# A change to a kernel

A Trainium2 kernel in Tile. Each change is traced through the code before it is run; then its result is given, and at the end why.

## The inputs

From the reference program:

~~~python
D_MODEL = 1024
BATCH = 1
SEQ = 256
DEPTH = 2
EPS = 1e-6
HEAD_DIM = 64
ATTN_Q_HEADS = 8
ATTN_KV_HEADS = 2
ATTN_GROUP = ATTN_Q_HEADS // ATTN_KV_HEADS
ATTN_WIDTH = ATTN_Q_HEADS * HEAD_DIM
KV_WIDTH = ATTN_KV_HEADS * HEAD_DIM
WINDOW = 128
ATTN_BLOCK = WINDOW
ROPE_THETA = 10000.0
SSM_HEADS = 8
SSM_HEAD_DIM = 64
SSM_WIDTH = SSM_HEADS * SSM_HEAD_DIM
SSM_GROUPS = 2
SSM_HEADS_PER_GROUP = SSM_HEADS // SSM_GROUPS
SSM_STATE = 128
CONV_WIDTH = 4
CONV_CH = SSM_WIDTH + 2 * SSM_GROUPS * SSM_STATE
CHUNK = 128
MIX_WIDTH = ATTN_WIDTH + SSM_WIDTH
IN_WIDTH = ATTN_WIDTH + 2 * KV_WIDTH + SSM_WIDTH + CONV_CH + SSM_HEADS
IN_SPLITS = [ATTN_WIDTH,
             ATTN_WIDTH + KV_WIDTH,
             ATTN_WIDTH + 2 * KV_WIDTH,
             ATTN_WIDTH + 2 * KV_WIDTH + SSM_WIDTH,
             ATTN_WIDTH + 2 * KV_WIDTH + SSM_WIDTH + CONV_CH]
FFN_DIM = 2816
N_EXPERTS = 8
TOP_K = 2
EXPERT_DIM = 3584
MOE_BLOCK = 256
N_DENSE = (DEPTH + 1) // 2
~~~

The reference program's inputs, by name, type and shape:

~~~text
x: float32 [1, 256, 1024]
c: float32 [1, 1024]
positions: int32 [1, 256]
ada_w: float32 [2, 1024, 6144]
ada_b: float32 [2, 6144]
norm_mix_g: float32 [2, 1024]
norm_ffn_g: float32 [2, 1024]
w_in: float32 [2, 1024, 2312]
w_out: float32 [2, 1024, 1024]
attn_sinks: float32 [2, 8]
conv_w: float32 [2, 4, 1024]
conv_b: float32 [2, 1024]
dt_bias: float32 [2, 8]
a_log: float32 [2, 8]
d_skip: float32 [2, 8]
ssm_norm_g: float32 [2, 512]
ffn_w_gate: float32 [1, 1024, 2816]
ffn_w_up: float32 [1, 1024, 2816]
ffn_w_down: float32 [1, 2816, 1024]
router_w: float32 [1, 1024, 8]
moe_w_gate: float32 [1, 8, 1024, 3584]
moe_w_up: float32 [1, 8, 1024, 3584]
moe_w_down: float32 [1, 8, 3584, 1024]
final_norm_g: float32 [1024]
~~~

## The kernel

This version passes the check below. Parts that the changes do not touch are left out, as marked.

~~~python
import numpy as np
from contextlib import ExitStack
import concourse.bass as bass
import concourse.tile as tile
from concourse import mybir
F32 = mybir.dt.float32
F32R = mybir.dt.float32r
I32 = mybir.dt.int32
U32 = mybir.dt.uint32
AF = mybir.ActivationFunctionType
OP = mybir.AluOpType
AX = mybir.AxisListType
P = 128
D = 1024
KT = D // P
T = 256
DEPTH = 2
EPS = 1e-6
IN_W = 2312
FFN = 2816
NE = 8
ED = 3584
CAP = P
NEG = -1.0e30
RAW = 2080
RAW_BUFS = 8
SPLIT_BUFS = 5
LOOK = 4
TWO_PI = [6.28125, 0.0019340515136718750, 1.25590001e-06, 1.15e-12]
def two_pi_parts():
    left = 2.0 * np.pi
    parts = []
    for bits in (9, 11, 11):
        e = np.floor(np.log2(left))
        q = 2.0 ** (e - bits + 1)
        v = np.floor(left / q) * q
        parts.append(float(v))
        left -= v
    parts.append(float(np.float32(left)))
    return parts
class Weight:
    def __init__(self, parts, nk, width):
        self.parts, self.half, self.width = parts, nk // 2, width
    def _at(self, which, k):
        t = self.parts[k // self.half][which]
        o = (k % self.half) * self.width
        return t[:, o:o + self.width]
    def hi(self, k, a=0, b=None):
        return self._at(0, k)[:, a:b]
    def lo(self, k, a=0, b=None):
        return self._at(1, k)[:, a:b]
class Stream:
    def __init__(self, nc, raw_pool, split_pool, units):
        self.nc, self.raw_pool, self.split_pool, self.units = nc, raw_pool, split_pool, units
        self.loaded = 0
        self.consumed = 0
        self.done = [False] * len(units)
        self.tiles = {}
        self.parts = {}
# ... lines 60 to 65 left out
    def pump(self):
        while self.consumed < len(self.units) and self.done[self.consumed]:
            self.consumed += 1
        while self.loaded < len(self.units) and self.loaded < self.consumed + RAW_BUFS:
            u = self.units[self.loaded]
            t = self.raw_pool.tile([P, RAW], F32, name="raw")
# ... lines 72 to 79 left out
    def _split(self):
        if self.split_unit is None:
            j = self.split_to
            while j < len(self.units) and self.units[j]["kind"] != "w":
                j += 1
            if j >= self.loaded:
                return False
            self.split_unit, self.split_half = j, 0
            self.parts[j] = []
# ... lines 89 to 92 left out
        hi = self.split_pool.tile([P, RAW // 2], F32R, name="hi")
        lo = self.split_pool.tile([P, RAW // 2], F32R, name="lo")
        nc.scalar.activation(hi[:, :h], t[:, a:a + h], AF.Copy)
        nc.vector.tensor_tensor(lo[:, :h], t[:, a:a + h], hi[:, :h].bitcast(F32), op=OP.subtract)
        self.parts[j].append((hi, lo))
        self.split_half += 1
        self.split_count += 1
# ... lines 100 to 103 left out
    def prime(self, n=LOOK):
        while self.split_count < self.used_count + n and self._split():
            pass
    def take_cols(self, tag):
        parts = self.take(tag, 2).parts
        return [[[parts[n][i][:, k * 512:(k + 1) * 512] for i in range(2)] for k in range(2)] for n in range(2)]
    def take(self, tag, nk):
        j = self.next
        u = self.units[j]
        assert u["kind"] == "w" and u["tag"] == tag, (u["tag"], tag)
        self.next += 1
        while j not in self.parts or len(self.parts[j]) < 2:
            assert self._split()
        return Weight(self.parts.pop(j), nk, u["n"] // nk)
    def used(self):
        self.used_count += 1
        self.prime()
    def take_raw(self, tag):
        j = self.next
        u = self.units[j]
        assert u["kind"] == "raw" and u["tag"] == tag, (u["tag"], tag)
        self.next += 1
        return j, self.tiles[j]
    def release(self, j):
        self.done[j] = True
        self.pump()
def trunk(ctx, tc, x, c, positions, ada_w, ada_b, norm_mix_g, norm_ffn_g, w_in, w_out, attn_sinks,
          conv_w, conv_b, dt_bias, a_log, d_skip, ssm_norm_g, ffn_w_gate, ffn_w_up, ffn_w_down,
          router_w, moe_w_gate, moe_w_up, moe_w_down, final_norm_g, inv_freq, out, dbg=None):
    nc = tc.nc
    V, A, G, PE = nc.vector, nc.scalar, nc.gpsimd, nc.tensor
    const = ctx.enter_context(tc.tile_pool(name="const", bufs=1))
    raw_pool = ctx.enter_context(tc.tile_pool(name="raws", bufs=RAW_BUFS))
    split_pool = ctx.enter_context(tc.tile_pool(name="splits", bufs=SPLIT_BUFS))
    act = ctx.enter_context(tc.tile_pool(name="act", bufs=1))
    psum = ctx.enter_context(tc.tile_pool(name="psum", bufs=1, space=bass.MemoryType.PSUM))
    def ps(tag):
        return psum.tile([P, 512], F32, name="ps_" + tag, tag=tag, bufs={"w": 3, "m": 3, "d": 1, "a": 1}[tag])
    def bcast_rows(src, n, off=0):
        return bass.AP(tensor=src.tensor, offset=src.offset + off, ap=[[0, P], [1, n]])
    units = []
    def add_w(tag, loads, n):
        units.append(dict(kind="w", tag=tag, loads=loads, n=n))
    def add_cols(tag, w2d, c0, width):
        for kh in range(2):
            src = w2d[kh * 512:(kh + 1) * 512, c0:c0 + width].rearrange("(k p) f -> p k f", p=P)
            add_w(tag, [(0, 4 * width, src)], 4 * width)
    def add_rows(tag, w2d, r0, nrow):
        src = w2d[r0:r0 + nrow * P, :].rearrange("(k p) f -> p k f", p=P)
        add_w(tag, [(0, nrow * D, src)], nrow * D)
    def add_ada(l, g, k):
        units.append(dict(kind="raw", tag=("ada", l, g, k), n=2048,
                          loads=[(0, 2048, ada_w[l, k * P:(k + 1) * P, g * 2048:(g + 1) * 2048])]))
    WIN = [("bc", 1792, 520), ("x", 1280, 512), ("q", 0, 512), ("kv", 512, 256), ("z0", 768, 256), ("z1", 1024, 256)]
    def win_units(l):
        out_ = []
        for tag, c0, width in WIN:
            if width == 256:
                src = w_in[l, :, c0:c0 + width].rearrange("(k p) f -> p k f", p=P)
                out_.append(lambda s=src, t=tag: add_w((t, l), [(0, 8 * 256, s)], 8 * 256))
            else:
                for kh in range(2):
                    src = w_in[l, kh * 512:(kh + 1) * 512, c0:c0 + width].rearrange("(k p) f -> p k f", p=P)
                    out_.append(lambda s=src, t=tag, w=width: add_w((t, l), [(0, 4 * w, s)], 4 * w))
        return out_
    FCH = [(i * 512, min(512, FFN - i * 512)) for i in range((FFN + 511) // 512)]
    def ffn_units():
        out_ = []
        for ci, (c0, w) in enumerate(FCH):
            for half in range(0, w, 256):
                for wt, tag in ((ffn_w_gate[0], "g"), (ffn_w_up[0], "u")):
                    src = wt[:, c0 + half:c0 + half + 256].rearrange("(k p) f -> p k f", p=P)
                    out_.append(lambda s=src, t=tag: add_w((t, "ffn"), [(0, 2048, s)], 2048))
                src = ffn_w_down[0, c0 + half:c0 + half + 256, :].rearrange("(k p) f -> p k f", p=P)
                out_.append(lambda s=src: add_w(("d", "ffn"), [(0, 2048, s)], 2048))
        return out_
    def add_ada_half(l, part, k2):
        src = ada_w[l, k2 * 2 * P:(k2 + 1) * 2 * P, 4096 + part * D:4096 + (part + 1) * D].rearrange("(k p) f -> p k f", p=P)
        units.append(dict(kind="raw", tag=("adah", l, part, k2), n=2048, loads=[(0, 2048, src)]))
    WO_ORDER = (2, 3, 0, 1)
    def wo_units(l):
        for kp in WO_ORDER:
            add_rows(("wo", l), w_out[l], kp * 256, 2)
# ... lines 187 to 209 left out
    def add_down(e, ch):
        for hf in range(2):
            r0 = ch * 512 + hf * 256
            if (e, ch, hf) == (NE - 1, 6, 1):
                src = moe_w_down[0, e, r0:r0 + 256, :].rearrange("(k p) f -> p k f", p=P)
                add_w(("d", e), [(n * D, (n + 1) * D, src[:, :, n * 512:(n + 1) * 512]) for n in range(2)], 2048)
            else:
                add_rows(("d", e), moe_w_down[0, e], r0, 2)
    pend_d = None
    for e in range(NE):
        for ch in range(7):
            for wt, tag in ((moe_w_gate, "g"), (moe_w_up, "u")):
                add_cols((tag, e), wt[0, e], ch * 512, 512)
            if pend_d is not None:
                add_down(*pend_d)
            pend_d = (e, ch)
    add_down(*pend_d)
    S = Stream(nc, raw_pool, split_pool, units)
    xtok = act.tile([P, 2, D], F32, name="xtok", tag="A8")
    for b in range(2):
        nc.sync.dma_start(xtok[:, b, :], x[0, b * P:(b + 1) * P, :])
    rows1 = act.tile([P, P], F32, name="rows1", tag="sq", bufs=3)
    rows2 = act.tile([P, P], F32, name="rows2", tag="sq", bufs=3)
# ... lines 233 to 243 left out
    small = const.tile([P, 4, DEPTH * 8], F32)
# ... lines 245 to 247 left out
    pos_i = const.tile([P, 2], I32)
    nc.scalar.dma_start(pos_i, bass.AP(tensor=positions.tensor, offset=positions.offset, ap=[[1, P], [P, 2]]))
    ifr = const.tile([P, 32], F32)
    nc.scalar.dma_start(ifr, bcast_rows(inv_freq, 32))
    rw = const.tile([P, KT, NE], F32)
    nc.scalar.dma_start(rw, router_w[0].rearrange("(k p) e -> p k e", p=P))
    jp = const.tile([P, P], F32)
    G.iota(jp, pattern=[[1, P]], base=0, channel_multiplier=-1, allow_small_or_imprecise_dtypes=True)
    iota_t = const.tile([P, T], F32)
    G.iota(iota_t, pattern=[[1, T]], base=0, channel_multiplier=0, allow_small_or_imprecise_dtypes=True)
    ident = const.tile([P, P], F32)
    V.tensor_scalar(ident, jp, 0.0, None, op0=OP.is_equal)
    tri = const.tile([P, P], F32)
    V.tensor_scalar(tri, jp, 0.0, None, op0=OP.is_ge)
    before = const.tile([P, P], F32)
    V.tensor_scalar(before, jp, 0.0, None, op0=OP.is_gt)
    BF = mybir.dt.bfloat16
    amask2 = const.tile([P, 2, T], BF)
    amask4 = const.tile([P, 4, P], BF)
    dmask4 = const.tile([P, 4, P], BF)
    identb = const.tile([P, P], BF)
# ... lines 269 to 271 left out
    for i in range(4):
        V.tensor_scalar(amask4[:, i, :], jp, 0.0, NEG, op0=OP.is_gt, op1=OP.mult)
        V.tensor_scalar(dmask4[:, i, :], jp, 0.0, NEG, op0=OP.is_lt, op1=OP.mult)
    V.tensor_copy(identb, ident)
    ones = const.tile([P, P], F32)
    V.memset(ones, 1.0)
    sel4 = const.tile([P, 1], F32)
    V.memset(sel4, 1.0 / 32.0)
    tok1 = const.tile([P, 2], F32)
    G.iota(tok1, pattern=[[P, 2]], base=1, channel_multiplier=1, allow_small_or_imprecise_dtypes=True)
    vt = const.tile([P, P], F32)
    p = ps("w")
    PE.transpose(p[:, 0:P], rows1, ident)
    PE.transpose(p[:, P:P + 104], rows2[0:104, :], ident[0:104, 0:104])
    V.tensor_copy(vt, p[:, 0:P])
    adab = const.tile([P, 96], F32)
    V.tensor_copy(adab, p[:, P + 8:P + 104])
    aneg = const.tile([P, DEPTH * 8], F32)
    A.activation(aneg, alog_bc, AF.Exp)
    V.tensor_scalar(aneg, aneg, -1.0, None, op0=OP.mult)
    ct = const.tile([P, KT], F32)
    A.activation(ct, p[:, P:P + 8], AF.Silu)
    xT = const.tile([P, KT, T], F32)
    for b in range(2):
        for h in range(2):
            p = ps("w")
            for k in range(4):
                PE.transpose(p[:, k * P:(k + 1) * P], xtok[:, b, (4 * h + k) * P:(4 * h + k + 1) * P], ident)
            V.tensor_copy(xT[:, 4 * h:4 * h + 4, b * P:(b + 1) * P], p.rearrange("p (k t) -> p k t", k=4))
    cs2 = const.tile([P, 2, 2, 64], F32)
    posf = const.tile([P, 2], F32)
    V.tensor_copy(posf, pos_i)
    tp = two_pi_parts()
    ang = act.tile([P, 2, 32], F32, name="ang", tag="t1a")
    for b in range(2):
        V.tensor_scalar(ang[:, b, :], ifr, posf[:, b:b + 1], None, op0=OP.mult)
    for w_ in range(2):
        kk = act.tile([P, 2, 32], F32, name="kk", tag="t1b")
        quarter = 0.25 if w_ == 0 else 0.0
        MAGIC = 12582912.0
        V.tensor_scalar(kk, ang, 1.0 / (2.0 * np.pi), quarter, op0=OP.mult, op1=OP.add)
        V.tensor_scalar(kk, kk, MAGIC, -MAGIC, op0=OP.add, op1=OP.add)
        r = act.tile([P, 2, 32], F32, name="rr", tag="t1c")
# ... lines 315 to 320 left out
        if w_ == 0:
            A.activation(cs2[:, 0, :, 0:32], r, AF.Sin)
            V.tensor_copy(cs2[:, 0, :, 32:64], cs2[:, 0, :, 0:32])
        else:
            A.activation(cs2[:, 1, :, 32:64], r, AF.Sin)
            V.tensor_scalar(cs2[:, 1, :, 0:32], cs2[:, 1, :, 32:64], -1.0, None, op0=OP.mult)
    modT = [const.tile([P, 48], F32, name=f"modT{l}") for l in range(DEPTH)]
    ada_ps = {}
    def ada_step(l, g, k):
        j, t = S.take_raw(("ada", l, g, k))
        if k == 0:
            ada_ps[0] = ps("a")
        p = ada_ps[0]
        for i in range(4):
            PE.matmul(p[32 * i:32 * i + 32, :], ct[:, k:k + 1].to_broadcast([P, 32]), t[:, i * 512:(i + 1) * 512],
                      start=(k == 0), stop=(k == KT - 1))
        S.release(j)
        if k == KT - 1:
            ada_out(l, g, p)
    ada_acc = {}
    def ada_late(l, g, k):
        j, t = S.take_raw(("ada", l, g, k))
        if k == 0:
            ada_acc[g] = act.tile([P, 2048], F32, name="adacc", tag=("A8", "B8", "xbc")[g])
            V.tensor_scalar(ada_acc[g], t[:, 0:2048], ct[:, 0:1], None, op0=OP.mult)
        else:
            V.scalar_tensor_tensor(ada_acc[g], t[:, 0:2048], ct[:, k:k + 1], ada_acc[g], op0=OP.mult, op1=OP.add)
        S.release(j)
# ... lines 349 to 353 left out
    def ada_out(l, g, p):
        r = act.tile([P, 512], F32, name="adar", tag="adar")
        A.activation(r, p, AF.Copy)
        p2 = ps("a")
        for i in range(4):
            PE.transpose(p2[:, i * P:(i + 1) * P], r[:, i * P:(i + 1) * P], ident)
        pv = p2.rearrange("p (j c) -> p c j", j=4)[:, 0:P:32, :]
        V.tensor_tensor(modT[l][:, g * 16:(g + 1) * 16].rearrange("p (c j) -> p c j", c=4), pv,
                        adab[:, l * 48 + g * 16:l * 48 + (g + 1) * 16].rearrange("p (c j) -> p c j", c=4), op=OP.add)
    def ada_half(l, part, k2):
# ... lines 364 to 374 left out
        if k2 == 3:
            r = act.tile([P, 512], F32, name="adar", tag="adar")
# ... lines 377 to 385 left out
    def mod(l, i):
        return modT[l][:, i * 8:(i + 1) * 8]
    def rsqrt(ss, scale, n, tag):
        v = act.tile([P, 2 * n], F32, name="rs_v", tag="rs_v")
        vh = v[:, n:2 * n]
        ti = act.tile([P, n], I32, name="rs_i", tag="rs_i")
        y = act.tile([P, n], I32, name="rs_y" + tag, tag="rs_y" + tag)
        t = act.tile([P, n], F32, name="rs_t", tag="rs_t")
# ... lines 394 to 403 left out
    class Norm:
        def __init__(self):
            self.p = None
        def add(self, k):
            if self.p is None:
                self.p = ps("m")
            sq = act.tile([P, T], F32, name="sq", tag="sq", bufs=3)
            A.activation(sq, xT[:, k, :], AF.Square)
            i = k % 4
            PE.matmul(self.p[32 * i:32 * i + 32, 0:T], ones[:, 0:32], sq, start=(k < 4), stop=(k >= 4))
        def rstd(self):
            part = act.tile([P, T], F32, name="npart", tag="kT")
            A.activation(part, self.p[:, 0:T], AF.Copy)
            p2 = ps("m")
            for b in range(2):
                PE.matmul(p2[:, b:b + 1], part[:, b * P:(b + 1) * P], sel4, start=True, stop=True)
            return rsqrt(p2[:, 0:2], 1.0 / D, 2, "n")
        def rstd_bc(self):
            y = self.rstd()
            p3 = ps("m")
            for b in range(2):
                PE.matmul(p3[:, b * P:(b + 1) * P], y[:, b:b + 1].to_broadcast([P, P]), ident, start=True, stop=True)
            return p3[:, 0:T]
    def make_amp(l, which):
        amp = act.tile([P, KT], F32, name="amp", tag="amp", bufs=2)
        g = vt[:, col["nmg" if which == 0 else "nfg"] + l * 8:][:, 0:8]
        V.scalar_tensor_tensor(amp, mod(l, 3 * which + 1), 1.0, g, op0=OP.add, op1=OP.mult)
        return amp
    def modulate(norm, l, which, amp):
        r = norm.rstd_bc()
        hi = act.tile([P, KT, T], F32R, name="act_hi", tag="act_hi")
        lo = act.tile([P, KT, T], F32R, name="act_lo", tag="act_lo")
        sh = mod(l, 3 * which)
        for k in range(KT):
            t = act.tile([P, T], F32, name="nt", tag="sq", bufs=3)
            V.scalar_tensor_tensor(t, xT[:, k, :], amp[:, k:k + 1], r, op0=OP.mult, op1=OP.mult)
            A.activation(hi[:, k, :], t, AF.Identity, bias=sh[:, k:k + 1])
            V.scalar_tensor_tensor(lo[:, k, :], t, sh[:, k:k + 1], hi[:, k, :].bitcast(F32), op0=OP.add, op1=OP.subtract)
        return hi, lo
    def mm3(o_, s_hi, s_lo, m_hi, m_lo, start, stop):
        PE.matmul(o_, s_hi, m_hi, start=start, stop=False, skip_group_check=True)
        PE.matmul(o_, s_hi, m_lo, start=False, stop=False, skip_group_check=True)
        PE.matmul(o_, s_lo, m_hi, start=False, stop=stop, skip_group_check=True)
    chains = []
    def spawn(gen):
        chains.append([gen, 0])
    def tick(n=1):
        for _ in range(n):
            for ch in list(chains):
                if ch[1] > 0:
                    ch[1] -= 1
                    continue
                try:
                    w_ = next(ch[0])
                    ch[1] = (w_ or 1) - 1
                except StopIteration:
                    chains.remove(ch)
    def drain():
        while chains:
            tick()
# ... lines 464 to 503 left out
    def hv(t):
        return t.rearrange("p (h d) -> p h d", h=8)
    def per_head(t):
        return t[:, :, None].to_broadcast([P, 8, 64])
    def mixer(l, h):
        xbc = act.tile([P, 8, T], F32, name="xbc", tag="xbc")
        zy = act.tile([P, 2, 2, 512], F32, name="zy", tag="B8")
        zs, yv = zy[:, 0], zy[:, 1]
        xx = act.tile([P, 2, 2, 512], F32, name="xx", tag="A8")
        xs, xd = xx[:, 0], xx[:, 1]
        mix = xs.rearrange("p b (a t) -> p (b a) t", t=T)
        vtok = act.tile([P, 2, P], F32, name="vtok", tag="vtok")
        kr = act.tile([P, 2, P], F32, name="kr", tag="kr")
        qT = xbc[:, 0:4, :]
        hcols = slice(l * 8, (l + 1) * 8)
        dv = act.tile([P, 6, 16], F32, name="dv", tag="dv")
        dta = act.tile([P, 16], F32, name="dta", tag="dta")
        acs = act.tile([P, 16], F32, name="acs", tag="acs")
        nacs = act.tile([P, 16], F32, name="nacs", tag="nacs")
        eac = act.tile([P, 16], F32, name="eac", tag="eac")
        dtr = act.tile([8, T], F32, name="dtr", tag="kT")
        late = {}
        cbm = act.tile([P, 4, P], F32, name="cbm", tag="cbm")
        btok = act.tile([P, 2, P], F32, name="btok", tag="btok")
        gs = act.tile([P, 2, 2], F32, name="gs", tag="gs")
        hp = act.tile([P, 512], F32, name="hp", tag="hp")
        dt = dv[:, 5, :]
        def rope(src, nh, b, dst):
            n = nh * 64
            m1 = act.tile([P, 512], F32, name="rm1", tag="rm", bufs=2)
            m2 = act.tile([P, 512], F32, name="rm2", tag="rm", bufs=2)
# ... lines 535 to 549 left out
        def k_chain(bs):
            for b in range(2):
                rope(bs[b][:, 0:P], 2, b, kr[:, b, :])
                A.activation(vtok[:, b, :], bs[b][:, P:2 * P], AF.Copy)
            yield 1
            p = ps("m")
            for b in range(2):
                PE.transpose(p[:, b * P:(b + 1) * P], kr[:, b, :], ident)
            yield 1
            late["kT"] = act.tile([P, T], F32, name="kT", tag="kT")
            A.activation(late["kT"], p[:, 0:T], AF.Copy)
            ready.add("k")
        def attn_unit(n, g, hf):
# ... lines 563 to 565 left out
            sm = act.tile([P, 512], F32, name="sm", tag="sm", bufs=4)
# ... lines 567 to 576 left out
            st = act.tile([P, 4, 4], F32, name="st", tag="st", bufs=3)
# ... lines 578 to 601 left out
            pt = act.tile([P, nb, nh, P], F32, name="pt", tag="pt", bufs=2)
# ... lines 603 to 614 left out
        def q_chain(bsq):
            qrs = {}
            for b in (1, 0):
                qrs[b] = act.tile([P, 512], F32, name="qr", tag="qr", bufs=2)
# ... lines 619 to 633 left out
        def mix_chain(g):
            yield from wait_for("win", *(("attn",) + u for u in units_a if u[1] == g))
            mhi, mlo = mixed
            i = 2 * g
            A.activation(mhi[:, i:i + 2, :], mix[:, i:i + 2, :], AF.Copy)
            V.tensor_tensor(mlo[:, i:i + 2, :], mix[:, i:i + 2, :], mhi[:, i:i + 2, :].bitcast(F32), op=OP.subtract)
            ready.add(("mix", g))
        def conv(b0, b1, base):
            for i in range(4):
                src = (b0, b1)[i // 2][:, (i % 2) * T:(i % 2 + 1) * T]
                ci = base + i
                cw = [vt[:, col["cw"] + (l * 4 + j) * 8 + ci:][:, 0:1] for j in range(4)]
                cb = vt[:, col["cb"] + l * 8 + ci:][:, 0:1]
                acc = xbc[:, ci, :]
                A.activation(acc, src, AF.Identity, scale=cw[3], bias=cb)
                for s_ in (1, 2, 3):
                    V.scalar_tensor_tensor(acc[:, s_:], src[:, :T - s_], cw[3 - s_], acc[:, s_:], op0=OP.mult, op1=OP.add)
                yield 1
            A.activation(xbc[:, base:base + 4, :], xbc[:, base:base + 4, :], AF.Silu)
# ... lines 653 to 655 left out
        def wait_for(*keys):
            while not all(k in ready for k in keys):
                yield 1
# ... lines 659 to 713 left out
        def decay(ch, g):
# ... lines 715 to 721 left out
            mt = act.tile([P, 4, P], F32, name="mt", tag="mt" if ch == 0 else "sm", bufs=2 if ch == 0 else 4)
# ... lines 723 to 733 left out
        def x_chain(b0, b1):
# ... lines 735 to 737 left out
            xdd = act.tile([P, 512], F32, name="xdd", tag="xdd")
            for b in range(2):
                p = ps("m")
                for i in range(4):
                    PE.transpose(p[:, i * P:(i + 1) * P], xbc[:, i, b * P:(b + 1) * P], ident)
                yield 1
                V.tensor_tensor(hv(xd[:, b, :]), hv(p), per_head(dt[:, b * 8:(b + 1) * 8]), op=OP.mult)
# ... lines 745 to 756 left out
            for ch in range(2):
                y = yv[:, ch, :]
                yield from wait_for(("decay", ch, 0), ("decay", ch, 1))
                yd = ps("m")
                for hh in range(8):
                    PE.matmul(yd[:, hh * 64:(hh + 1) * 64], mts[ch, hh // 4][:, hh % 4, :], xd[:, ch, hh * 64:(hh + 1) * 64],
                              start=True, stop=True)
                if ch == 1:
# ... lines 765 to 770 left out
                if ch == 1:
                    t_ = act.tile([P, 512], F32, name="yo", tag="rm", bufs=2)
# ... lines 773 to 775 left out
        def ssm_out(g):
# ... lines 777 to 780 left out
            for ch in range(2):
                j_ = act.tile([P, 256], F32, name="gj", tag="gj")
# ... lines 783 to 790 left out
            for i in range(2):
                for ch in range(2):
                    o_ = i * T + ch * P
                    PE.transpose(p_[:, o_:o_ + P], yg[:, ch, i * P:(i + 1) * P], ident)
            yield from wait_for("win")
            yield 1
# ... lines 797 to 805 left out
        spawn(bc_chain(*feat_tile(l, h, "bc", 520, True)))
        spawn(x_chain(*feat_tile(l, h, "x", 512, False)[:2]))
        spawn(q_chain(tok_tile(l, h, "q", 512)))
        spawn(k_chain(tok_tile(l, h, "kv", 256)))
# ... lines 810 to 817 left out
        mhi = act.tile([P, KT, T], F32R, name="mx_hi", tag="act_hi")
        mlo = act.tile([P, KT, T], F32R, name="mx_lo", tag="act_lo")
# ... lines 820 to 822 left out
    def out_proj(l, m, norm, route=None):
        mhi, mlo, ready = m
        banks = [ps("w"), ps("w"), ps("w"), ps("d")]
        for n, kp in enumerate(WO_ORDER):
            while (("mix", kp) if kp < 2 else ("ssm", kp - 2)) not in ready:
                tick()
            w = S.take(("wo", l), 2)
            if n == 3 and route:
                route.prepare()
            for k in range(2):
                kk_ = 2 * kp + k
                last = n == 3 and k == 1
                for m_ in range(8):
                    b = banks[m_ // 2][:, (m_ % 2) * T:(m_ % 2 + 1) * T]
                    mm3(b, w.hi(k, m_ * P, (m_ + 1) * P), w.lo(k, m_ * P, (m_ + 1) * P), mhi[:, kk_, :], mlo[:, kk_, :],
                        n == 0 and k == 0 and m_ % 2 == 0, last)
                    if last:
                        V.scalar_tensor_tensor(xT[:, m_, :], b, mod(l, 2)[:, m_:m_ + 1], xT[:, m_, :], op0=OP.mult, op1=OP.add)
                        norm.add(m_)
                        if route:
# ... lines 843 to 846 left out
                tick()
        assert not chains
    def ffn(h, fill):
        hi, lo = h
# ... lines 851 to 854 left out
        def filler():
            count[0] += 1
            for _ in range(ada_at[count[0] - 1]):
                fill.pop(0)()
        def proj(tag, i):
            b = ps("m")
            w = S.take((tag, "ffn"), 8)
            for hf in range(2):
                for m_ in range(2):
                    for k in range(4 * hf, 4 * hf + 4):
                        mm3(b[:, m_ * T:(m_ + 1) * T], w.hi(k, m_ * P, (m_ + 1) * P), w.lo(k, m_ * P, (m_ + 1) * P),
                            hi[:, k, :], lo[:, k, :], k == 0 and m_ == 0, k == KT - 1)
                S.used()
            filler()
            return b
        def down(i, hh, hl):
            w = S.take(("d", "ffn"), 2)
            for k in range(2):
                for m_ in range(8):
                    mm3(dn[m_ // 2][:, (m_ % 2) * T:(m_ % 2 + 1) * T], w.hi(k, m_ * P, (m_ + 1) * P),
                        w.lo(k, m_ * P, (m_ + 1) * P), hh[:, k, :], hl[:, k, :],
                        i == 0 and k == 0 and m_ % 2 == 0, i == nh - 1 and k == 1)
                S.used()
            filler()
        for i in range(nh):
            g = proj("g", i)
            u = proj("u", i)
            sg = act.tile([P, 512], F32, name="sg", tag="rm", bufs=2)
            A.activation(sg, g, AF.Silu)
            V.tensor_tensor(sg, sg, u, op=OP.mult)
            hh = act.tile([P, 2, T], F32R, name="hh", tag="mt", bufs=2)
            hl = act.tile([P, 2, T], F32R, name="hl", tag="pt", bufs=2)
            sgv = sg.rearrange("p (a b) -> p a b", a=2)
            A.activation(hh, sgv, AF.Copy)
            V.tensor_tensor(hl, sgv, hh.bitcast(F32), op=OP.subtract)
            down(i, hh, hl)
        assert not fill
        return dn
    def overflow(cnt_i, slot, gfull, htok_h, htok_l):
        ecol = act.tile([P, 1], F32, name="ecol", tag="ecol")
        V.memset(ecol, 0.0)
        cnt = nc.values_load(cnt_i[0:1, 0:1], min_val=0, max_val=T)
        with tc.If(cnt > CAP):
            with tc.For_i(0, NE, 1) as e:
                overflow_expert(e, ecol, slot, gfull, htok_h, htok_l)
    def overflow_expert(e, ecol, slot, gfull, htok_h, htok_l):
        sel = act.tile([P, NE], F32, name="osel", tag="osel")
        V.tensor_scalar(sel, iota_t[:, 0:NE], ecol, None, op0=OP.is_equal)
        junk = act.tile([P, NE], F32, name="ojunk", tag="ojunk")
        so = act.tile([P, 2], F32, name="oso", tag="oso")
        mvo = act.tile([P, 2, 2], F32, name="omv", tag="omv")
        oh = act.tile([P, 2, P], F32, name="ooh", tag="kr")
# ... lines 907 to 913 left out
        p_ = ps("m")
        for b in range(2):
            PE.matmul(p_[:, 0:2], oh[:, b, :], mvo[:, b, :], start=(b == 0), stop=(b == 1))
        info = act.tile([P, 2], F32, name="oinfo", tag="oinfo")
        V.tensor_copy(info, p_[:, 0:2])
        xg = act.tile([P, KT, P], F32, name="oxg", tag="xbc")
        for k in range(KT):
            p_ = ps("m")
            n = 0
            for src in (htok_h, htok_l):
                for b in range(2):
                    PE.matmul(p_[:, 0:P], src[:, b, k * P:(k + 1) * P].bitcast(F32), oh[:, b, :], start=(n == 0), stop=(n == 3))
                    n += 1
            V.tensor_copy(xg[:, k, :], p_[:, 0:P])
        def load(w, r0, c0):
            t = act.tile([P, 512], F32, name="ow", tag="sm", bufs=4)
            nc.sync.dma_start(t, w[0, bass.ds(e, 1), r0:r0 + P, c0:c0 + 512].rearrange("e p f -> p (e f)"))
            return t
        y = (ps("w"), ps("m"))
        for ch in range(7):
            gu = []
            for w in (moe_w_gate, moe_w_up):
                b = ps("w")
                for k in range(KT):
                    PE.matmul(b, xg[:, k, :], load(w, k * P, ch * 512), start=(k == 0), stop=(k == KT - 1))
                gu.append(b)
            sg = act.tile([P, 512], F32, name="osg", tag="mt", bufs=2)
            A.activation(sg, gu[0], AF.Silu)
            V.tensor_tensor(sg, sg, gu[1], op=OP.mult)
            p_ = ps("m")
            for j in range(4):
                PE.transpose(p_[:, j * P:(j + 1) * P], sg[:, j * P:(j + 1) * P], ident)
            ht = act.tile([P, 512], F32, name="oht_", tag="pt", bufs=2)
            V.tensor_copy(ht, p_)
            for j in range(4):
                for n in range(2):
                    PE.matmul(y[n], ht[:, j * P:(j + 1) * P], load(moe_w_down, ch * 512 + j * P, n * 512),
                              start=(ch == 0 and j == 0), stop=(ch == 6 and j == 3))
        ys = []
        for n in range(2):
            ys.append(act.tile([P, 512], F32, name="oys", tag="qr", bufs=2))
            V.tensor_scalar(ys[n], y[n], info[:, 1:2], None, op0=OP.mult)
        oht = act.tile([P, T], F32, name="ooht", tag="kT")
        V.tensor_scalar(info[:, 0:1], info[:, 0:1], -1.0, None, op0=OP.add)
        V.tensor_scalar(oht, iota_t, info[:, 0:1], None, op0=OP.is_equal)
        for m_ in range(KT):
            p_ = ps("m")
            PE.matmul(p_[:, 0:T], ys[m_ // 4][:, m_ % 4 * P:(m_ % 4 + 1) * P], oht, start=True, stop=True)
            V.scalar_tensor_tensor(xT[:, m_, :], p_[:, 0:T], mod(1, 5)[:, m_:m_ + 1], xT[:, m_, :], op0=OP.mult, op1=OP.add)
    class Route:
        def __init__(self, amp, norm):
            self.amp, self.norm = amp, norm
        def prepare(self):
            amp, sh = self.amp, mod(1, 3)
            xr = act.tile([P, 2, KT, P], F32, name="xr", tag="xbc")
            self.diag, self.shb = xr[:, 0], xr[:, 1].rearrange("p k f -> p (k f)")
            V.tensor_tensor(self.diag, ident[:, None, :].to_broadcast([P, KT, P]), amp[:, :, None].to_broadcast([P, KT, P]),
                            op=OP.mult)
            self.rwa = act.tile([P, KT, NE], F32, name="rwa", tag="rwa")
            V.tensor_tensor(self.rwa, rw, amp[:, :, None].to_broadcast([P, KT, NE]), op=OP.mult)
            self.lb = act.tile([P, NE], F32, name="lb", tag="lb")
            self.mv = act.tile([P, 2, NE, 2], F32, name="mv", tag="mv")
            V.tensor_copy(self.mv[:, :, :, 0], tok1[:, :, None].to_broadcast([P, 2, NE]))
            lb_ps = ps("a")
            for k in range(KT):
                PE.matmul(lb_ps[:, 0:NE], sh[:, k:k + 1].to_broadcast([P, P]), rw[:, k, :], start=(k == 0), stop=(k == KT - 1))
            V.tensor_copy(self.lb, lb_ps[:, 0:NE])
            for hf in range(2):
                p_ = ps("m")
                for k in range(4):
                    kk_ = hf * 4 + k
                    PE.matmul(p_[:, k * P:(k + 1) * P], sh[:, kk_:kk_ + 1].to_broadcast([P, P]), ident, start=True, stop=True)
                A.activation(self.shb[:, hf * 512:(hf + 1) * 512], p_, AF.Copy)
            self.lg = ps("a")
            self.xp = []
        def add(self, k):
            for b in range(2):
                PE.matmul(self.lg[:, b * NE:(b + 1) * NE], xT[:, k, b * P:(b + 1) * P], self.rwa[:, k, :],
                          start=(k == 0 and b == 0), stop=(k == KT - 1), skip_group_check=True)
            if k % 4 == 3:
                hf = k // 4
                for b in range(2):
                    p_ = ps("d" if hf and b else "w")
                    for j in range(4):
                        PE.matmul(p_[:, j * P:(j + 1) * P], xT[:, hf * 4 + j, b * P:(b + 1) * P], self.diag[:, hf * 4 + j, :],
                                  start=True, stop=True)
                    self.xp.append((hf, b, p_))
    def moe(route):
        r = route.norm.rstd()
        lo8 = act.tile([P, 2, NE], F32, name="lo8", tag="lo8")
        mx = act.tile([P, 2, 8], F32, name="mx8", tag="mx8")
        ix = act.tile([P, 2, 8], U32, name="ix8", tag="ix8")
        gg = act.tile([P, 2, 2], F32, name="gg", tag="gg")
        dd = act.tile([P, 3, 2], F32, name="dd", tag="dd")
        oh8 = act.tile([P, 2, 2, NE], F32, name="oh8", tag="oh8")
        og8 = act.tile([P, 2, 2, NE], F32, name="og8", tag="og8")
        gfull = act.tile([P, 2, NE], F32, name="gfull", tag="gfull")
        msk = act.tile([P, 2, NE], F32, name="msk", tag="msk")
        slot = act.tile([P, 2, NE], F32, name="slot", tag="slot")
        for b in range(2):
            V.scalar_tensor_tensor(lo8[:, b, :], route.lg[:, b * NE:(b + 1) * NE], r[:, b:b + 1], route.lb, op0=OP.mult, op1=OP.add)
        for b in range(2):
            V.max(mx[:, b, :], lo8[:, b, :])
        for b in range(2):
            V.max_index(ix[:, b, :], mx[:, b, :], lo8[:, b, :])
        V.tensor_tensor(oh8, iota_t[:, None, None, 0:NE].to_broadcast([P, 2, 2, NE]), ix[:, :, 0:2, None].to_broadcast([P, 2, 2, NE]),
                        op=OP.is_equal)
        V.tensor_tensor(msk, oh8[:, :, 0, :], oh8[:, :, 1, :], op=OP.add)
        pp = ps("m")
        PE.matmul(pp[:, 0:8], before, msk[:, 0, :], start=True, stop=True)
        PE.matmul(pp[:, 8:16], before, msk[:, 1, :], start=True, stop=False)
        PE.matmul(pp[:, 8:16], ones, msk[:, 0, :], start=False, stop=True)
        V.tensor_tensor(slot, pp[:, 0:16].rearrange("p (b e) -> p b e", b=2), msk, op=OP.mult)
        V.scalar_tensor_tensor(slot, msk, -1.0, slot, op0=OP.add, op1=OP.add)
        htok_h = act.tile([P, 2, D], F32R, name="htok_h", tag="A8")
        htok_l = act.tile([P, 2, D], F32R, name="htok_l", tag="B8")
        for hf, b, p_ in route.xp:
            sl = slice(hf * 512, (hf + 1) * 512)
            t = act.tile([P, 512], F32, name="ht", tag="sm", bufs=4)
            V.scalar_tensor_tensor(t, p_, r[:, b:b + 1], route.shb[:, sl], op0=OP.mult, op1=OP.add)
            A.activation(htok_h[:, b, sl], t, AF.Copy)
            (G if (hf, b) != (0, 1) else V).tensor_tensor(htok_l[:, b, sl], t, htok_h[:, b, sl].bitcast(F32), op=OP.subtract)
        V.tensor_tensor(dd[:, 0, :], mx[:, :, 1], mx[:, :, 0], op=OP.subtract)
        A.activation(dd[:, 1, :], dd[:, 0, :], AF.Exp)
        V.tensor_scalar(dd[:, 0, :], dd[:, 1, :], 1.0, None, op0=OP.add)
        V.reciprocal(gg[:, :, 0], dd[:, 0, :])
        V.tensor_tensor(gg[:, :, 1], dd[:, 1, :], gg[:, :, 0], op=OP.mult)
        V.tensor_tensor(og8, oh8, gg[:, :, :, None].to_broadcast([P, 2, 2, NE]), op=OP.mult)
        V.tensor_tensor(gfull, og8[:, :, 0, :], og8[:, :, 1, :], op=OP.add)
        mv = route.mv
        V.tensor_copy(mv[:, :, :, 1], gfull)
        cmax = act.tile([P, 1], F32, name="cmax", tag="cmax")
        cp = ps("m")
        PE.matmul(cp[:, 0:8], ones, msk[:, 0, :], start=True, stop=False)
        PE.matmul(cp[:, 0:8], ones, msk[:, 1, :], start=False, stop=True)
        V.tensor_reduce(cmax, cp[:, 0:8], axis=AX.X, op=OP.max)
        cnt_i = act.tile([P, 1], I32, name="cnt_i", tag="cnt_i")
        V.tensor_copy(cnt_i, cmax)
        inf = act.tile([P, NE, 2], F32, name="inf", tag="inf")
        def onehot(e):
            oh = act.tile([P, 2, 2, P], F32R, name="oh", tag="hp")
            for q in range(2):
                for b in range(2):
                    V.tensor_scalar(oh[:, b, q, :], iota_t[:, 0:P], slot[:, b, e + q:e + q + 1], None, op0=OP.is_equal)
            return oh
        def info(e, oh):
            p_ = ps("m")
            for q in range(2):
                for b in range(2):
                    PE.matmul(p_[:, q * 2:q * 2 + 2], oh[:, b, q, :].bitcast(F32), mv[:, b, e + q, :],
                              start=(b == 0), stop=(b == 1))
            V.tensor_copy(inf[:, e:e + 2, :], p_[:, 0:4].rearrange("p (q c) -> p q c", q=2))
        xg = [act.tile([P, KT, 2, P], F32R, name=t, tag=t) for t in ("act_hi", "act_lo")]
        def gather_part(oh, k2):
            for src, dst in ((htok_h, xg[0]), (htok_l, xg[1])):
# ... lines 1069 to 1075 left out
                if dst is xg[1]:
                    V.tensor_copy(d_, p_)
                else:
                    A.activation(d_, p_, AF.Copy)
        def gather(e, oh):
            return [lambda k2=k2: gather_part(oh, k2) for k2 in range(4)] + [lambda: info(e, oh)]
        pend = []
        def step_pend():
            if pend:
                pend.pop(0)()
        def proj(tag, e, b, parts=()):
            q = e % 2
            parts = list(parts)
            for kh in range(2):
                w = S.take((tag, e), 4)
                for k in range(4):
                    kk_ = kh * 4 + k
                    if parts and k % 2 == 0:
                        parts.pop(0)()
                    mm3(b, xg[0][:, kk_, q, :], xg[1][:, kk_, q, :], w.hi(k), w.lo(k), kk_ == 0, kk_ == KT - 1)
                    if k % 2:
                        S.used()
            while parts:
                parts.pop(0)()
            step_pend()
        def transp(sg):
            p_ = ps("m")
            for j in range(4):
                PE.transpose(p_[:, j * P:(j + 1) * P], sg[:, j * P:(j + 1) * P], ident)
            hh = act.tile([P, 4, P], F32R, name="hh", tag="mt", bufs=2)
            hl = act.tile([P, 4, P], F32R, name="hl", tag="pt", bufs=2)
            pv = p_.rearrange("p (j s) -> p j s", j=4)
            A.activation(hh, pv, AF.Copy)
            V.tensor_tensor(hl, pv, hh.bitcast(F32), op=OP.subtract)
            return hh, hl
        def down(e, ch, y, hh, hl):
            for hf in range(2):
                if (e, ch, hf) == (NE - 1, 6, 1):
                    for n_, w in enumerate(S.take_cols(("d", e))):
                        for k in range(2):
                            mm3(y[n_], hh[:, 2 + k, :], hl[:, 2 + k, :], w[k][0], w[k][1], False, k == 1)
                        S.used()
                    continue
                w = S.take(("d", e), 2)
                for k in range(2):
                    for n_ in range(2):
                        j = hf * 2 + k
                        mm3(y[n_], hh[:, j, :], hl[:, j, :], w.hi(k, n_ * 512, (n_ + 1) * 512),
                            w.lo(k, n_ * 512, (n_ + 1) * 512), ch == 0 and j == 0, ch == 6 and j == 3)
                    S.used()
        def combine(e, y):
            gcol = inf[:, e, 1:2]
            yh, yl = [], []
            for n_ in range(2):
                yh.append(act.tile([P, 512], F32R, name="yh", tag="sm", bufs=4))
                yl.append(act.tile([P, 512], F32R, name="yl", tag="sm", bufs=4))
                A.activation(yh[n_], y[n_], AF.Copy, scale=gcol)
                V.scalar_tensor_tensor(yl[n_], y[n_], gcol, yh[n_].bitcast(F32), op0=OP.mult, op1=OP.subtract)
            oht = act.tile([P, T], F32R, name="oht", tag="kr")
            idx = act.tile([P, 1], F32, name="idx", tag="idx")
            V.tensor_scalar(idx, inf[:, e, 0:1], -1.0, None, op0=OP.add)
            V.tensor_scalar(oht, iota_t, idx, None, op0=OP.is_equal)
            def piece(m2):
                p_ = ps("m")
                for k in range(2):
                    m_ = m2 * 2 + k
                    c0 = m_ % 4 * P
                    PE.matmul(p_[:, k * T:(k + 1) * T], yh[m_ // 4][:, c0:c0 + P], oht, start=True, stop=False)
                    PE.matmul(p_[:, k * T:(k + 1) * T], yl[m_ // 4][:, c0:c0 + P], oht, start=False, stop=True)
                for k in range(2):
                    m_ = m2 * 2 + k
                    V.scalar_tensor_tensor(xT[:, m_, :], p_[:, k * T:(k + 1) * T], mod(1, 5)[:, m_:m_ + 1], xT[:, m_, :],
                                           op0=OP.mult, op1=OP.add)
            return [lambda m2=m2: piece(m2) for m2 in range(4)]
        prev = None
        y = None
        for e in range(NE):
            if e == 4:
                overflow(cnt_i, slot, gfull, htok_h, htok_l)
            parts = gather(0, onehot(0)) if e == 0 else ()
            for ch in range(7):
                g = ps("w")
                proj("g", e, g, parts)
                parts = ()
                if prev is not None:
                    hh, hl = transp(prev[0])
                u = ps("w")
                proj("u", e, u)
                ahead = ch == 6 and e % 2 and e + 1 < NE
                if ahead:
                    oh = onehot(e + 1)
                sg = act.tile([P, 512], F32, name="sg", tag="rm", bufs=2)
                A.activation(sg, g, AF.Silu)
                V.tensor_tensor(sg, sg, u, op=OP.mult)
                if prev is not None:
                    _, pe_, pch, py = prev
                    down(pe_, pch, py, hh, hl)
                    if pch == 6:
                        pend.extend(combine(pe_, py))
                if ch == 0:
                    y = (ps("d"), ps("a"))
                if ahead:
                    for f in gather(e + 1, oh):
                        f()
                prev = (sg, e, ch, y)
        while pend:
            step_pend()
        finish(prev[0], prev[1], prev[3], inf, transp, down)
    def finish(sg, e, y, inf, transp, down):
        rows = act.tile([P, 2, D], F32, name="rows", tag="xbc")
        gate, fgb = rows[:, 0], rows[:, 1]
        nc.scalar.dma_start(fgb, bcast_rows(final_norm_g, D))
        for hf in range(2):
            p_ = ps("m")
            for k in range(4):
                kk_ = hf * 4 + k
                PE.matmul(p_[:, k * P:(k + 1) * P], mod(1, 5)[:, kk_:kk_ + 1].to_broadcast([P, P]), ident, start=True, stop=True)
            A.activation(gate[:, hf * 512:(hf + 1) * 512], p_, AF.Copy)
        oht = act.tile([P, T], F32R, name="oht", tag="kr")
        idx = act.tile([P, 1], F32, name="idx", tag="idx")
        V.tensor_scalar(idx, inf[:, e, 0:1], -1.0, None, op0=OP.add)
        V.tensor_scalar(oht, iota_t, idx, None, op0=OP.is_equal)
        hh, hl = transp(sg)
        banks = {}
        for hf in range(2):
            for b in range(2):
                p_ = ps("m" if (hf, b) == (1, 1) else "w")
                banks[hf, b] = p_
                for k in range(4):
                    PE.matmul(p_[:, k * P:(k + 1) * P], xT[:, hf * 4 + k, b * P:(b + 1) * P], ident,
                              start=(k == 0), stop=False, skip_group_check=True)
        down(e, 6, y, hh, hl)
        gcol = inf[:, e, 1:2]
        ot = act.tile([P, 2, D], F32, name="ot", tag="A8")
        ss = act.tile([P, 2, 2], F32, name="fss", tag="gs")
        sq = act.tile([P, 512], F32, name="fsq", tag="adar")
        for hf in range(2):
            sl = slice(hf * 512, (hf + 1) * 512)
            t = act.tile([P, 512], F32, name="yt", tag="sm", bufs=4)
            yh = act.tile([P, 512], F32R, name="yh", tag="qr", bufs=2)
            yl = act.tile([P, 512], F32R, name="yl", tag="rm", bufs=2)
            V.scalar_tensor_tensor(t, y[hf], gcol, gate[:, sl], op0=OP.mult, op1=OP.mult)
            A.activation(yh, t, AF.Copy)
            V.tensor_tensor(yl, t, yh.bitcast(F32), op=OP.subtract)
            for b in range(2):
                p_ = banks[hf, b]
                for i, w in enumerate((yh, yl)):
                    PE.matmul(p_, oht[:, b * P:(b + 1) * P], w, start=False, stop=(i == 1), skip_group_check=True)
                A.activation(sq, p_, AF.Square, accum_out=ss[:, b, hf:hf + 1])
                V.tensor_tensor(ot[:, b, sl], p_, fgb[:, sl], op=OP.mult)
        tot = act.tile([P, 2], F32, name="ftot", tag="ftot")
        V.tensor_tensor(tot, ss[:, :, 0], ss[:, :, 1], op=OP.add)
        r = rsqrt(tot, 1.0 / D, 2, "n")
        for b in range(2):
            for hf in range(2):
                sl = slice(hf * 512, (hf + 1) * 512)
                if hf:
                    A.activation(ot[:, b, sl], ot[:, b, sl], AF.Copy, scale=r[:, b:b + 1])
                else:
                    V.tensor_scalar(ot[:, b, sl], ot[:, b, sl], r[:, b:b + 1], None, op0=OP.mult)
                nc.sync.dma_start(out[0, b * P:(b + 1) * P, sl], ot[:, b, sl])
# ... lines 1237 to 1254 left out
    for k2 in range(4):
        ada_half(0, 1, k2)
    dn = ffn(h, [lambda n=n: ada_late(1, n // KT, n % KT) for n in range(n_late)])
    norm = Norm()
    for m_ in range(8):
        V.scalar_tensor_tensor(xT[:, m_, :], dn[m_ // 2][:, (m_ % 2) * T:(m_ % 2 + 1) * T], mod(0, 5)[:, m_:m_ + 1],
                               xT[:, m_, :], op0=OP.mult, op1=OP.add)
        norm.add(m_)
    amp = make_amp(1, 0)
# ... lines 1264 to 1269 left out
_INS = ["x", "c", "positions", "ada_w", "ada_b", "norm_mix_g", "norm_ffn_g", "w_in", "w_out", "attn_sinks", "conv_w",
        "conv_b", "dt_bias", "a_log", "d_skip", "ssm_norm_g", "ffn_w_gate", "ffn_w_up", "ffn_w_down", "router_w",
        "moe_w_gate", "moe_w_up", "moe_w_down", "final_norm_g"]
def inv_freq_table():
    return (10000.0 ** (-np.arange(0, 64, 2) / 64.0)).astype(np.float32)
def kernel(**inputs):
    import concourse.bacc as bacc
    from concourse.bass_utils import run_bass_kernel_spmd
    nc = bacc.Bacc("TRN2", target_bir_lowering=False, num_devices=1)
    arrays, args = {}, []
    for name in _INS:
        a = np.ascontiguousarray(inputs[name])
        arrays["in_" + name] = a
        args.append(nc.dram_tensor("in_" + name, a.shape, mybir.dt.from_np(a.dtype), kind="ExternalInput").ap())
    f = inv_freq_table()
    arrays["in_inv_freq"] = f
    args.append(nc.dram_tensor("in_inv_freq", f.shape, mybir.dt.from_np(f.dtype), kind="ExternalInput").ap())
    args.append(nc.dram_tensor("out_0", (1, T, D), F32, kind="ExternalOutput").ap())
# ... lines 1288 to 1292 left out
~~~

## The check

Each version is built for the chip and then run in the instruction-level simulator with its race detector on. The run must end, and the outputs must be finite and agree with the reference within bounds. A version can fail by a data race, a semaphore race, a deadlock, NaN or inf, wrong values, a read of memory that it has not written, or a refusal by the build. The simulator fills memory that was never written with NaN and refuses most reads of bytes that still belong to an earlier tile. Tile gives a tile its slot at its first write; tiles of one tag take their slots in the order in which the code first writes them, while other ready work may be reordered; a deadlock over slots is found when the kernel is built.

## Change 1, to the kernel above

~~~diff
--- before.py
+++ after.py
@@ -137,8 +137,14 @@
     split_pool = ctx.enter_context(tc.tile_pool(name="splits", bufs=SPLIT_BUFS))
     act = ctx.enter_context(tc.tile_pool(name="act", bufs=1))
     psum = ctx.enter_context(tc.tile_pool(name="psum", bufs=1, space=bass.MemoryType.PSUM))
+    ring = {"w": ["w0", "w1", "w2"], "m": ["m0", "m1", "m2"], "d": ["d"], "a": ["a"]}
     def ps(tag):
-        return psum.tile([P, 512], F32, name="ps_" + tag, tag=tag, bufs={"w": 3, "m": 3, "d": 1, "a": 1}[tag])
+        t = ring[tag].pop(0)
+        ring[tag].append(t)
+        return psum.tile([P, 512], F32, name="ps_" + t, tag=t)
+    def keep(tag):
+        t = ring[tag].pop(0)
+        return psum.tile([P, 512], F32, name="ps_" + t, tag=t)
     def bcast_rows(src, n, off=0):
         return bass.AP(tensor=src.tensor, offset=src.offset + off, ap=[[0, P], [1, n]])
     units = []
@@ -1154,6 +1160,8 @@
                 overflow(cnt_i, slot, gfull, htok_h, htok_l)
             parts = gather(0, onehot(0)) if e == 0 else ()
             for ch in range(7):
+                if (e, ch) == (NE - 1, 5):
+                    fin = prefinish(e, inf)
                 g = ps("w")
                 proj("g", e, g, parts)
                 parts = ()
@@ -1178,10 +1186,10 @@
                     for f in gather(e + 1, oh):
                         f()
                 prev = (sg, e, ch, y)
-        while pend:
-            step_pend()
-        finish(prev[0], prev[1], prev[3], inf, transp, down)
-    def finish(sg, e, y, inf, transp, down):
+        assert not pend
+        hh, hl = transp(prev[0])
+        finish(prev[1], prev[3], fin, inf, lambda: down(prev[1], prev[2], prev[3], hh, hl))
+    def prefinish(e, inf):
         rows = act.tile([P, 2, D], F32, name="rows", tag="xbc")
         gate, fgb = rows[:, 0], rows[:, 1]
         nc.scalar.dma_start(fgb, bcast_rows(final_norm_g, D))
@@ -1195,16 +1203,20 @@
         idx = act.tile([P, 1], F32, name="idx", tag="idx")
         V.tensor_scalar(idx, inf[:, e, 0:1], -1.0, None, op0=OP.add)
         V.tensor_scalar(oht, iota_t, idx, None, op0=OP.is_equal)
-        hh, hl = transp(sg)
         banks = {}
-        for hf in range(2):
-            for b in range(2):
-                p_ = ps("m" if (hf, b) == (1, 1) else "w")
-                banks[hf, b] = p_
-                for k in range(4):
-                    PE.matmul(p_[:, k * P:(k + 1) * P], xT[:, hf * 4 + k, b * P:(b + 1) * P], ident,
-                              start=(k == 0), stop=False, skip_group_check=True)
-        down(e, 6, y, hh, hl)
+        for hf, b in ((0, 0), (0, 1), (1, 0)):
+            banks[hf, b] = keep("w" if hf else "m")
+            xbank(hf, b, banks[hf, b])
+        return gate, fgb, oht, banks
+    def xbank(hf, b, p_):
+        for k in range(4):
+            PE.matmul(p_[:, k * P:(k + 1) * P], xT[:, hf * 4 + k, b * P:(b + 1) * P], ident,
+                      start=(k == 0), stop=False, skip_group_check=True)
+    def finish(e, y, fin, inf, last_down):
+        gate, fgb, oht, banks = fin
+        banks[1, 1] = keep("w")
+        xbank(1, 1, banks[1, 1])
+        last_down()
         gcol = inf[:, e, 1:2]
         ot = act.tile([P, 2, D], F32, name="ot", tag="A8")
         ss = act.tile([P, 2, 2], F32, name="fss", tag="gs")
~~~

### Trace

1. Diff, in order.
 - `ring`/`ps`: the pool tags "w" (3 buffers), "m" (3), "d", "a" become eight tags `w0..w2`, `m0..m2`, `d`, `a`, each with the pool's `bufs=1`; `ps` rotates a Python list.
 - `keep`: pops a tag and does not put it back.
 - `moe` loop: `prefinish(e, inf)` is called at (7, 5).
 - After the loop: `assert not pend`, `transp(prev[0])`, and `finish` with a lambda for the last `down`.
 - `prefinish`: the `rows`, `oht`, `idx` code (tags xbc, kr, idx), then three kept banks filled by `xbank`.
 - `xbank`/`finish`: the fourth bank comes from `keep("w")`, then `last_down()`.

2. Space and names. Eight tags of one [P, 512] F32 tile each are 2 KiB per partition each, so eight banks, which is all of PSUM. The old 3+3+1+1 is also eight. `ring` exists before any `ps` call. `prefinish`, `xbank` and `finish` are defined in `trunk` beside `moe`, so they resolve when called. This closes.

3. What rotation changes. Before, a tile of tag "w" could take any of three slots as one became free. Now its tag is fixed at the `ps` call, and a tile three calls later on the same ring must have exactly that bank. Question: does any code hold one tile over three or more later `ps` calls on its ring, where the holder's last access depends on the later tile? Each user has to be checked.

4. `out_proj`: `banks = [ps("w"), ps("w"), ps("w"), ps("d")]` takes all three w tags. In `Route.add`, `ps("w")` at k = 3 comes when `m_` = 3. The first such call takes the tag of `banks[0]`, whose outputs for m_ = 0, 1 have already been read by `V.scalar_tensor_tensor(xT...)`. The second takes the tag of `banks[1]`, m_ = 2, 3 also done. At k = 7, `hf`=1, b=0 takes `banks[2]` (m_ = 4, 5 done), and b=1 takes "d" (m_ = 6, 7 done). The printed part closes; lines 843 to 846 are left out.

5. `Norm`: `self.p = ps("m")` is held over `add`. Then `rstd` copies it to `part` and takes the next m tag, and `rstd_bc` takes a third. No wrap back occurs before the copy. Closed. The mixer chains interleave on ring m with partly unseen lines, so nothing is concluded for them.

6. Main expert loop. `g = ps("w")` and `u = ps("w")` per ch, both read by `sg` in the same ch; `pp`, `cp`, `info`, `transp` and `piece` tiles on m are each consumed promptly. For y, `(ps("d"), ps("a"))` at e+1 ch 0 follows the `combine` of the old y. No held tile blocks its own successor.

7. `overflow_expert`, built at e == 4 inside `tc.If` and `tc.For_i`. The count decides only whether it runs; its instructions are scheduled in either case. Quoted: `y = (ps("w"), ps("m"))`, then `for ch in range(7)` with `b = ps("w")` twice per trip and `p_ = ps("m")` once. Call the head of ring w at that moment wA, then wB, wC; ring m: mA, mB, mC.
 - `y[0]` is wA, `y[1]` is mA.
 - ch 0: gate b is wB, up b is wC, `p_` is mB. The down matmuls first write y[0] and y[1], with `start=(ch == 0 and j == 0)`.
 - ch 1: gate b pops wA, the same single-buffer tag as y[0].

8. Is y[0] releasable by then? Its accessors include the down matmuls of every ch up to `stop=(ch == 6 and j == 3)`, and after the loop `V.tensor_scalar(ys[n], y[n], info[:, 1:2], ...)`. So its release follows that read. But y[0]'s matmul in ch 1 reads `ht`, copied from `p_`, transposed from `sg`, which is `A.activation(sg, gu[0], AF.Silu)` of ch 1's gate tile. That gate tile needs wA for its first matmul. Thus: gate(ch 1) waits for the release of y[0]; the release waits for y[0]'s ch 1 to 6 accesses; those wait for gate(ch 1). That is a cycle.

9. Can reordering open it? First writes on tag wA follow code order: y[0] is first written in ch 0, before gate(ch 1). If gate(ch 1) were first instead, y[0]'s ch 0 matmuls would still precede y[0]'s ch 1 use, which needs all of ch 1, but that order is not the code's. The tag has `bufs=1`, since `ps` no longer passes a count and the pool says `bufs=1`; no second slot exists. In the earlier version y[0] held one of three "w" slots and the gate and up tiles used the other two, so no cycle. The m ring repeats it: ch 1 takes mC, ch 2 takes mA, held by y[1]. Several further trips collide as well.

10. The remaining hunks. `pend` gets four pieces at e = 7 ch 0 after both `proj` calls; ch 1 pops two and ch 2 pops two, so it is empty before ch 5. Hence xT is final when `xbank` reads it, and the assertion holds.

11. Kept banks: two from m and one from w at (7, 5), after the two gate `p_` tiles on m are copied out. Left: w two tags, m one. ch 5 and 6 use g and u on two w tags and `transp` on the last m. `finish` then takes `keep("w")`, the tag of ch 6's `g`, already read by Silu. Each kept bank opens with `start=(k == 0)`, and later matmuls there use `start=False`, so the bank-wide clear happens once, as the Trainium skill's PSUM page requires for accumulation sharing a bank. `oht` on tag kr follows e = 6's pieces. No fault found here.

12. Weighing. The only fault that rests on printed lines is the slot cycle of steps 7 to 9. It depends on no schedule and no data, because the conditional block is scheduled whatever the routing gives. The other new accesses look sound. The expected failure is a deadlock over PSUM slots found while the kernel is built, with ch 1's gate tile waiting for the bank that `y[0]` holds.

Verdict before the run: it deadlocks (chance of passing: 4 in 100).

### Result

The version deadlocked.

~~~text
DeadlockException: Deadlock detected!
Tile ps_w1_9998 (needed by I-10001, InstMatmult from kernel.py::944) is waiting for a slot of tag 'w1' of pool 'psum' (bufs=1); all of that tag's slots are held by ps_w1_9912.
Tile ow_10011 (needed by I-10012, InstDMACopy from kernel.py::936) is waiting for a slot of tag 'sm' of pool 'act' (bufs=4); all of that tag's slots are held by ow_10002, ow_10005, ow_10008, ow_9999.
If the tiles on a line above must be live at the same time, raise bufs= for their tag or give some of them another tag.
  line 1300, in kernel: with tile.TileContext(nc) as tc, ExitStack() as ctx:
~~~

## Trying a fix

Steps 7 to 9 found it: `ps_w1_9912` is `y[0]`, and `ps_w1_9998` is the gate tile of ch 1. The four `ow` tiles on `sm` only queue behind I-10001. Both `y` banks must leave their rings until `ys` is written, then return.

~~~diff
--- before.py
+++ after.py
@@ -936,5 +936,6 @@
             nc.sync.dma_start(t, w[0, bass.ds(e, 1), r0:r0 + P, c0:c0 + 512].rearrange("e p f -> p (e f)"))
             return t
-        y = (ps("w"), ps("m"))
+        held = (ring["w"][0], ring["m"][0])
+        y = (keep("w"), keep("m"))
         for ch in range(7):
             gu = []
@@ -960,4 +961,6 @@
             ys.append(act.tile([P, 512], F32, name="oys", tag="qr", bufs=2))
             V.tensor_scalar(ys[n], y[n], info[:, 1:2], None, op0=OP.mult)
+        ring["w"].append(held[0])
+        ring["m"].append(held[1])
         oht = act.tile([P, T], F32, name="ooht", tag="kT")
         V.tensor_scalar(info[:, 0:1], info[:, 0:1], -1.0, None, op0=OP.add)
~~~

Gate and up now alternate on two w tags and `p_` on two m tags, so neither `y` bank is asked for while held. Both rings are back at three before `prefinish`, which leaves two w and one m. No PSUM is added. The remaining risk is a second fault in the early opening of the final banks, or in a left-out line such as those of `gather_part`; the printed accesses there close, so passing is likely. Chance of passing: 88 in 100.

The patched version passed the check.

The pass confirms that holding the two `y` banks out of their rings until `ys` is written clears the deadlock, and that no second fault shows in this check; the patched version was not run on a chip. The patch cures the fault and gives up no part of the change. The message named a w tag, and no run tested the `keep("m")` half alone. The printed code shows no other place to mend.

## Why change 1 failed

With one slot to a tag, a held tile must be released before the next tile of that tag can be written, so its last use may not depend on that next tile. This follows from the slot rule stated with the check, with `bufs=1` in `pool` `psum`, and from the code's order of `ps` calls. Before the change these lines were protected because tag "w" had three interchangeable slots, as had "m": the tiles of later trips took the slots that `y` left free.

On a chip. The build stops while the instructions are being ordered, so no program exists and nothing reaches a chip.

The trace in hindsight. The verdict before the run was right. Steps 7 and 8 decided it, and they hold: the gate tile of ch 1 pops the tag of `y[0]`, whose release lies after ch 6.

Step 9's second cycle, on ring m (`p_` of ch 2 against `y[1]`), recounts correctly. It is not in the message, and the patched version removes it with `keep("m")`.

Steps 4 and 5 left open what rests on left-out lines: when `Route.add` is called, and the mixer chains. The patched version, whose ring keeps its form there, passes, so in this check no fault came from them, nor from the assertion and the kept banks of steps 10 and 11.

To carry over. When a pool tag with several slots is split into single-slot tags handed out in rotation, look for every tile held across a loop and count the calls on its ring until its own tag returns. Include conditional code such as `overflow_expert`, which is scheduled whatever the data.
